# Regrouping the layer-0 modulation weight loads into long runs over the Y and raw pools, with the remaining gate blocks issued at fixed tile counts

A Trainium2 kernel in Tile, reviewed for correctness before it was run.

## The reference

~~~python
import math
import jax, jax.numpy as jnp
from jax import lax
import numpy as np
D_MODEL = 2048
BATCH = 1
SEQ = 128
DEPTH = 2
DEC_BATCH = 1
DEC_SEQ = 256
PAST_LEN = 128
GRID_W = 64
D_MIX = D_MODEL
N_MIXERS = 4
D_BRANCH = D_MIX // N_MIXERS
N_FFT_GROUPS = 4
FFT_GROUP = D_BRANCH // N_FFT_GROUPS
POOL_WINDOWS = (2, 4, 8, 16)
POOL_GROUP = D_BRANCH // len(POOL_WINDOWS)
N_ATT_HEADS = 4
DIFF_HEAD = D_BRANCH // (2 * N_ATT_HEADS)
QK_DIM = 2 * DIFF_HEAD
V_DIM = 2 * DIFF_HEAD
N_FREQ = DIFF_HEAD // 4
CONV_WIDTH = 31
ROPE_BASE = 10000.0
EPS = 1e-6
Q_BLOCK = 128
N_IN_CHUNKS = 11
D_IN_PROJ = N_IN_CHUNKS * D_BRANCH
kernel_name = 'hybrid_diffusion_parallel_mixer_step'
def rmsnorm(x, g):
    xf = x.astype(jnp.float32)
    y = xf * lax.rsqrt(jnp.mean(xf * xf, axis=-1, keepdims=True) + EPS)
    return (y * g.astype(jnp.float32)).astype(x.dtype)
def layernorm(x, g, b):
    xf = x.astype(jnp.float32)
    mu = jnp.mean(xf, axis=-1, keepdims=True)
    var = jnp.mean(jnp.square(xf - mu), axis=-1, keepdims=True)
    y = (xf - mu) * lax.rsqrt(var + EPS)
    return (y * g.astype(jnp.float32) + b.astype(jnp.float32)).astype(x.dtype)
def axial_rope_tables(rows):
    t_row = jnp.repeat(jnp.arange(rows), GRID_W).astype(jnp.float32)
    t_col = jnp.tile(jnp.arange(GRID_W), rows).astype(jnp.float32)
    inv = ROPE_BASE ** (-jnp.arange(N_FREQ, dtype=jnp.float32) / N_FREQ)
    ang = jnp.stack([t_row[:, None] * inv, t_col[:, None] * inv], axis=1)
    return jnp.cos(ang), jnp.sin(ang)
def apply_rope(x, cos, sin):
    xs = x.astype(jnp.float32).reshape(x.shape[:-1] + (2, 2, N_FREQ))
    x1, x2 = xs[..., 0, :], xs[..., 1, :]
    cs, sn = cos[:, None], sin[:, None]
    y = jnp.stack([x1 * cs - x2 * sn, x2 * cs + x1 * sn], axis=-2)
    return y.reshape(x.shape).astype(x.dtype)
def fourier_mix(u, w_f):
    b, s, _ = u.shape
    uf = u.astype(jnp.float32).reshape(b, s, N_FFT_GROUPS, FFT_GROUP)
    mixed = jnp.fft.fft2(uf, axes=(1, 3), norm='ortho').real
    return mixed.reshape(b, s, D_BRANCH).astype(u.dtype) @ w_f
def pool_mix(u, w_pool, pool_scale):
    b, s, _ = u.shape
    uf = u.astype(jnp.float32)
    cs = jnp.pad(jnp.cumsum(uf, axis=1), ((0, 0), (1, 0), (0, 0)))
    t = jnp.arange(s)
    outs = []
    for gi, w in enumerate(POOL_WINDOWS):
        lo = jnp.clip(t - w // 2, 0, s)
        hi = jnp.clip(t - w // 2 + w, 0, s)
        sl = slice(gi * POOL_GROUP, (gi + 1) * POOL_GROUP)
        csg = cs[..., sl]
        mean = (csg[:, hi] - csg[:, lo]) / (hi - lo).astype(jnp.float32)[:, None]
        outs.append(mean - uf[..., sl])
    pooled = jnp.stack(outs, axis=2).astype(u.dtype)
    mixed = jnp.einsum('bsgc,gcd->bsgd', pooled, w_pool)
    return mixed.reshape(b, s, D_BRANCH) * pool_scale
def conv_module(a, g_glu, dw, dw_b, ln_g, ln_b, w_pw):
    u = a * jax.nn.sigmoid(g_glu)
    pad = CONV_WIDTH // 2
    y = lax.conv_general_dilated(u, dw[:, None, :].astype(u.dtype), window_strides=(1,),
                                 padding=[(pad, pad)], dimension_numbers=('NWC', 'WIO', 'NWC'),
                                 feature_group_count=D_BRANCH) + dw_b
    y = jax.nn.silu(layernorm(y, ln_g, ln_b))
    return y @ w_pw
def diff_attention(q, k, v, lam):
    b, h, sq = q.shape[:3]
    nblk = sq // Q_BLOCK
    qb = jnp.moveaxis(q.reshape(b, h, nblk, Q_BLOCK, 2, DIFF_HEAD), 2, 0)
    def block(qi):
        s = jnp.einsum('bhqmd,bhkmd->bhmqk', qi, k,
                       preferred_element_type=jnp.float32) * (DIFF_HEAD ** -0.5)
        p = jax.nn.softmax(s, axis=-1)
        att = p[:, :, 0] - lam * p[:, :, 1]
        return jnp.einsum('bhqk,bhkv->bhqv', att.astype(v.dtype), v)
    ob = lax.map(block, qb)
    return jnp.moveaxis(ob, 0, 2).reshape(b, h, sq, V_DIM)
def trunk_layer(x, cvec, l, p, rope=None, ctx_k=None, ctx_v=None):
    b, s, _ = x.shape
    shift, scale, gate = jnp.split(jax.nn.silu(cvec) @ p['w_mod'][l] + p['b_mod'][l], 3, axis=-1)
    h = rmsnorm(x, p['norm_g'][l]) * (1 + scale) + shift
    (f_x, f_g, p_x, p_g, q, k, v, a_g, c_a, c_b, c_g) = jnp.split(h @ p['w_in'][l], N_IN_CHUNKS, axis=-1)
    y_f = fourier_mix(f_x, p['w_fourier'][l]) * jax.nn.silu(f_g)
    y_p = pool_mix(p_x, p['w_pool'][l], p['pool_scale'][l]) * jax.nn.silu(p_g)
    y_c = conv_module(c_a, c_b, p['conv_dw'][l], p['conv_dw_b'][l], p['conv_ln_g'][l],
                      p['conv_ln_b'][l], p['w_conv_pw'][l]) * jax.nn.silu(c_g)
    q = q.reshape(b, s, N_ATT_HEADS, 2, DIFF_HEAD).transpose(0, 2, 1, 3, 4)
    k = k.reshape(b, s, N_ATT_HEADS, 2, DIFF_HEAD).transpose(0, 2, 1, 3, 4)
    v = v.reshape(b, s, N_ATT_HEADS, V_DIM).transpose(0, 2, 1, 3)
    lam_init = 0.8 - 0.6 * math.exp(-0.3 * l)
    lq1, lk1, lq2, lk2 = p['diff_lambda'][l].astype(jnp.float32)
    lam = jnp.exp(jnp.sum(lq1 * lk1)) - jnp.exp(jnp.sum(lq2 * lk2)) + lam_init
    if rope is None:
        o = diff_attention(q, k, v, lam)
    else:
        cos, sin = rope
        k_all = jnp.concatenate([ctx_k, apply_rope(k, cos, sin)], axis=2)
        v_all = jnp.concatenate([ctx_v, v], axis=2)
        o = diff_attention(apply_rope(q, cos, sin), k_all, v_all, lam)
    o = rmsnorm(o, p['subln_g'][l]) * (1 - lam_init)
    y_a = o.transpose(0, 2, 1, 3).reshape(b, s, D_BRANCH) * jax.nn.silu(a_g)
    y = jnp.concatenate([y_f, y_p, y_a, y_c], axis=-1) @ p['w_out'][l]
    return x + gate * y, k, v
def setup_inputs(seed: int = 0) -> dict:
    key = jax.random.key(seed)
    ks = jax.random.split(key, 24)
    f32 = jnp.float32
    def nrm(k, shape, scale=1.0):
        return jax.random.normal(k, shape, f32) * scale
    return {
        'x_prompt': nrm(ks[0], (BATCH, SEQ, D_MODEL)),
        'x_sample': nrm(ks[1], (DEC_BATCH, DEC_SEQ, D_MODEL)),
        'cache_k': nrm(ks[2], (DEC_BATCH, DEPTH, N_ATT_HEADS, PAST_LEN, QK_DIM)),
        'cache_v': nrm(ks[3], (DEC_BATCH, DEPTH, N_ATT_HEADS, PAST_LEN, V_DIM)),
        'c': nrm(ks[4], (DEC_BATCH, D_MODEL)),
        'c_ctx': nrm(ks[5], (D_MODEL,)),
        'norm_g': 1.0 + nrm(ks[6], (DEPTH, D_MODEL), 0.02),
        'w_mod': nrm(ks[7], (DEPTH, D_MODEL, 3 * D_MODEL), 0.3 * D_MODEL ** -0.5),
        'b_mod': nrm(ks[8], (DEPTH, 3 * D_MODEL), 0.02),
        'w_in': nrm(ks[9], (DEPTH, D_MODEL, D_IN_PROJ), D_MODEL ** -0.5),
        'w_fourier': nrm(ks[10], (DEPTH, D_BRANCH, D_BRANCH), D_BRANCH ** -0.5),
        'w_pool': nrm(ks[11], (DEPTH, len(POOL_WINDOWS), POOL_GROUP, POOL_GROUP), POOL_GROUP ** -0.5),
        'pool_scale': 1.0 + nrm(ks[12], (DEPTH, D_BRANCH), 0.02),
        'diff_lambda': nrm(ks[13], (DEPTH, 4, DIFF_HEAD), 0.1),
        'subln_g': 1.0 + nrm(ks[14], (DEPTH, V_DIM), 0.02),
        'conv_dw': nrm(ks[15], (DEPTH, CONV_WIDTH, D_BRANCH), CONV_WIDTH ** -0.5),
        'conv_dw_b': nrm(ks[16], (DEPTH, D_BRANCH), 0.02),
        'conv_ln_g': 1.0 + nrm(ks[17], (DEPTH, D_BRANCH), 0.02),
        'conv_ln_b': nrm(ks[18], (DEPTH, D_BRANCH), 0.02),
        'w_conv_pw': nrm(ks[19], (DEPTH, D_BRANCH, D_BRANCH), D_BRANCH ** -0.5),
        'w_out': nrm(ks[20], (DEPTH, D_MIX, D_MODEL), D_MIX ** -0.5),
        'final_g': 1.0 + nrm(ks[21], (D_MODEL,), 0.02),
    }
def reference(x_prompt, x_sample, cache_k, cache_v, c, c_ctx, norm_g, w_mod, b_mod, w_in,
              w_fourier, w_pool, pool_scale, diff_lambda, subln_g, conv_dw, conv_dw_b,
              conv_ln_g, conv_ln_b, w_conv_pw, w_out, final_g):
    p = {'norm_g': norm_g, 'w_mod': w_mod, 'b_mod': b_mod, 'w_in': w_in, 'w_fourier': w_fourier,
         'w_pool': w_pool, 'pool_scale': pool_scale, 'diff_lambda': diff_lambda,
         'subln_g': subln_g, 'conv_dw': conv_dw, 'conv_dw_b': conv_dw_b, 'conv_ln_g': conv_ln_g,
         'conv_ln_b': conv_ln_b, 'w_conv_pw': w_conv_pw, 'w_out': w_out}
    x = x_prompt
    ctx_keys, ctx_vals = [], []
    for l in range(DEPTH):
        x, k, v = trunk_layer(x, c_ctx, l, p)
        ctx_keys.append(k.reshape(k.shape[:3] + (QK_DIM,)))
        ctx_vals.append(v)
    y_prompt = rmsnorm(x, final_g)
    new_cache_k = jnp.stack(ctx_keys, axis=1)
    new_cache_v = jnp.stack(ctx_vals, axis=1)
    rows = x_sample.shape[1] // GRID_W
    rope = axial_rope_tables(rows)
    x = x_sample
    for l in range(DEPTH):
        ck = cache_k[:, l]
        ctx_k = ck.reshape(ck.shape[:3] + (2, DIFF_HEAD))
        x, _, _ = trunk_layer(x, c[:, None, :], l, p, rope, ctx_k, cache_v[:, l])
    y_sample = rmsnorm(x, final_g)
    return (y_prompt, y_sample, new_cache_k, new_cache_v)
_drawn_inputs = setup_inputs
def setup_inputs(seed=0):
    import zlib
    import numpy as np
    out = dict(_drawn_inputs(seed))
    spreads = {}
    factors = {'cache_k': 2.92,
     'norm_g': 2.841,
     'pool_scale': 8.0,
     'diff_lambda': 8.0,
     'subln_g': 51.129,
     'conv_dw_b': 8.0,
     'conv_ln_g': 57.681,
     'conv_ln_b': 57.628,
     'final_g': 7.462}
    for name, (base, spread) in spreads.items():
        noise = np.random.default_rng([zlib.crc32(name.encode()), seed]).standard_normal(out[name].shape)
        drawn = base * np.exp(spread * noise) if base else spread * noise
        out[name] = __import__('jax').numpy.asarray(drawn.astype(out[name].dtype))
    for name, factor in factors.items():
        out[name] = (out[name] * factor).astype(out[name].dtype)
    return out
~~~

## The kernel before

This version passed the check below.

Parts that the change does not touch are left out, as marked.

~~~python
import math
from contextlib import ExitStack
import concourse.bass as bass
import concourse.tile as tile
from concourse import mybir
from concourse._compat import with_exitstack
F32 = mybir.dt.float32
F32R = mybir.dt.float32r
AF = mybir.ActivationFunctionType
ALU = mybir.AluOpType
AX = mybir.AxisListType
P = 128
D = 2048
SEQ = 128
DEC = 256
NT = SEQ + DEC
DEPTH = 2
KC = D // P
BR = 512
NIN = 11 * BR
GRID_W = 64
EPS = 1e-6
WINDOWS = (2, 4, 8, 16)
CONV_W = 31
TB = NT // P
NC = P // 2 + 1
F_X, F_G, P_X, P_G, Q_, K_, V_, A_G, C_A, C_B, C_G = range(11)
Y_F, Y_P, Y_A, Y_C = range(4)
VEC_EARLY = [("c_ctx", KC), ("c", KC), ("norm_g", DEPTH * KC), ("b_mod", DEPTH * 3 * KC)]
VEC_LATE = [("final_g", KC), ("dw_b", 8), ("ln_g", 8), ("ln_b", 8), ("pscale", 8), ("subln", DEPTH),
            ("dw", DEPTH * CONV_W * 4)]
CONST_PARTS = VEC_EARLY + [
# ... lines 33 to 43 left out
CONST_OFF = {}
# ... lines 45 to 48 left out
CONST_COLS = _o
# ... lines 50 to 55 left out
):
    nc = tc.nc
    PRIO = 1000
    PE0, PE1, DV0, DV1 = 78, 45, 61, 34
    NS, NG = 5, 2
    WF, WP, WQ, WC = 3, 2, 3, 0
    YC1, YC2, YC3, YT = 1, 4, 1, 2
    NB1, NB2 = 2, 2
    YA = 5
    BP = 2
    WARM = 3
    one = ctx.enter_context(tc.tile_pool(name="one", bufs=1))
    big = {n: ctx.enter_context(tc.tile_pool(name="p" + n, bufs=k))
           for n, k in (("H", 8), ("X", 4), ("M", 4), ("Y", 5))}
    cvp = ctx.enter_context(tc.tile_pool(name="cvp", bufs=1))
    pbp = ctx.enter_context(tc.tile_pool(name="pbp", bufs=4))
    cap = ctx.enter_context(tc.tile_pool(name="cap", bufs=1))
    rawp = ctx.enter_context(tc.tile_pool(name="rawp", bufs=5))
    hip = ctx.enter_context(tc.tile_pool(name="hip", bufs=6))
    lop = ctx.enter_context(tc.tile_pool(name="lop", bufs=6))
    kvp = ctx.enter_context(tc.tile_pool(name="kvp", bufs=2))
    tiny = ctx.enter_context(tc.tile_pool(name="tiny", bufs=2))
    tmpp = ctx.enter_context(tc.tile_pool(name="tmpp", bufs=2))
    mmp = ctx.enter_context(tc.tile_pool(name="mmp", bufs=4, space=bass.MemoryType.PSUM))
    smp = ctx.enter_context(tc.tile_pool(name="smp", bufs=3, space=bass.MemoryType.PSUM))
    mdp = ctx.enter_context(tc.tile_pool(name="mdp", bufs=1, space=bass.MemoryType.PSUM))
    drp = ctx.enter_context(tc.tile_pool(name="drp", bufs=1, space=bass.MemoryType.DRAM))
# ... lines 83 to 86 left out
    def gtile(pool, s, shape=(P, 4, NT), dt=F32):
        return big[pool].tile(list(shape), dt, tag=pool, name=nm(s))
    def cvtile(s):
        return cvp.tile([P, 4, 432], F32, tag="cv", name=nm(s))
    def sm(s, shape=(P, 512)):
        return smp.tile(list(shape), F32, tag="sm", name=nm(s))
    def tt(out, a, b, op, eng=None):
        (eng or nc.vector).tensor_tensor(out=out, in0=a, in1=b, op=op)
    def stt(out, a, s, b, op0, op1):
        nc.vector.scalar_tensor_tensor(out=out, in0=a, scalar=s, in1=b, op0=op0, op1=op1)
    def act(out, a, func, **kw):
        nc.scalar.activation(out=out, in_=a, func=func, **kw)
    def copy_a(out, a, scale=1.0):
        nc.scalar.activation(out=out, in_=a, func=AF.Copy, scale=scale)
    cst = one.tile([P, CONST_COLS], F32, tag="cst", name="cst")
    def cview(n):
# ... lines 103 to 112 left out
    ones = one.tile([P, P], F32, tag="ones", name="ones")
# ... lines 114 to 116 left out
    eps_t = one.tile([P, 1], F32, tag="eps", name="eps_t")
    nc.vector.memset(eps_t, EPS)
    cmod = one.tile([P, KC, 32], F32, tag="cmod", name="cmod")
# ... lines 120 to 127 left out
    for g in range(4):
        xT.append(gtile("X", "xT"))
        nc.sync.dma_start(out=xT[g], in_=x_in[g])
    act(cmod[:, :, 0], cview("c_ctx"), AF.Silu)
    act(cmod[:, :, 1], cview("c"), AF.Silu)
    warm = one.tile([P, 1], F32, tag="warm", name="warm")
    ncol = cview("norm_g")
    bcol = cview("b_mod")
    xd = [drp.tile([P, 4, NT], F32, tag=f"xd{g}", name=f"xd{g}") for g in range(4)]
# ... lines 137 to 140 left out
    for g in range(4):
        sq = gtile("M", "xsq0")
        xsq.append(sq)
        act(sq[:, 0:2, :], xT[g][:, 0:2, :], AF.Square)
        if g == 0:
# ... lines 146 to 149 left out
    def late_vectors():
        nc.sync.dma_start(out=cst[:, o1:], in_=consts[:, o1:])
        nc.vector.tensor_scalar(out=cview("dw"), in0=cview("dw"), scalar1=0.5, scalar2=None, op0=ALU.mult)
    def col(n, i, k=1):
        return cview(n)[:, i:i + k]
    nlam = one.tile([P, DEPTH], F32, tag="nlam", name="nlam")
    lam_init = [0.8 - 0.6 * math.exp(-0.3 * l) for l in range(DEPTH)]
    def make_lambda():
        lbc = kvp.tile([P, DEPTH * 4 * 64], F32, tag="kv", name="lbc")
# ... lines 159 to 163 left out
        lsum = tiny.tile([P, DEPTH, 2], F32, tag="lsum", name="lsum")
        nc.vector.tensor_reduce(out=lsum, in_=lprod, axis=AX.X, op=ALU.add)
        lexp = tiny.tile([P, DEPTH, 2], F32, tag="lexp", name="lexp")
        act(lexp, lsum, AF.Exp)
        for l in range(DEPTH):
            stt(nlam[:, l:l + 1], lexp[:, l, 1:2], -lam_init[l], lexp[:, l, 0:1], ALU.add, ALU.subtract)
    prio = [None]
    def ahead():
        return tc.high_priority(offset=PRIO if prio[0] else 0)
    def halves(raw, src, fold, widths):
        flat = raw.rearrange("p a b -> p (a b)") if len(raw.shape) == 3 else raw
        hs, ls = [], []
        with ahead():
# ... lines 177 to 179 left out
        for i, w in enumerate(widths):
            hi = hip.tile([P, 512], F32R, tag="hi", name=nm("hi"))
            lo = lop.tile([P, 512], F32R, tag="lo", name=nm("lo"))
            r = flat[:, 512 * i:512 * i + w]
            with ahead():
                copy_a(hi[:, :w], r)
                tt(lo[:, :w], r, hi[:, :w].bitcast(F32), ALU.subtract)
            hs.append(hi)
            ls.append(lo)
        return hs, ls
    def wtile(src, nk=None, shape=(P, 2, 512), fold=None):
        nk = nk or shape[1]
        n = shape[2]
        raw = rawp.tile(list(shape), F32, tag="raw", name=nm("raw"))
        hs, ls = halves(raw, (raw[:, :nk], src), fold, [min(512, nk * n - o) for o in range(0, nk * n, 512)])
        def part(ts):
            def at(j, cs=slice(0, n)):
                i, o = divmod(j * n, 512)
                return ts[i][:, o + cs.start:o + cs.stop]
            return at
        return part(hs), part(ls)
    def w_src(name, l, k0, c0, nk=2, n=512):
        def rows(a):
            return a[l, k0 * P:(k0 + nk) * P, c0:c0 + n].reshape(nk, P, n).transpose(1, 0, 2)
        return packs[name].take(rows, (P, nk, n))
    AB = [one.tile([P, KC, 2, 2], F32, tag=f"AB{l}", name=f"AB{l}") for l in range(DEPTH)]
    GT = [one.tile([P, KC, 2], F32, tag=f"GT{l}", name=f"GT{l}") for l in range(DEPTH)]
    mod_ps = {}
    MOD = ("shift", "scale", "gate")
    def mod_items(l, segs, nk):
        return [(l, segs, k0, nk) for k0 in range(0, KC, nk)]
    def mod_item(l, segs, k0, nk):
        nb = sum(n for _, _, n in segs)
        w = nb * P
        if prio[0]:
            raw = rawp.tile([P, nk, nb, P], F32, tag="raw", name=nm("mraw"))
        else:
            raw = gtile("Y", "mraw", (P, nk, nb, P))
        with ahead():
            def rows(a):
                parts = []
                for kind, b0, n in segs:
                    c0 = MOD.index(kind) * D + b0 * P
                    parts.append(a[l, k0 * P:(k0 + nk) * P, c0:c0 + n * P].reshape(nk, P, n, P))
                import numpy as np
                return np.concatenate(parts, axis=2).transpose(1, 0, 2, 3)
            nc.sync.dma_start(out=raw, in_=packs["w_mod"].take(rows, (P, nk, nb, P)))
        key = (l, segs)
        if k0 == 0:
            mod_ps[key] = mdp.tile([P, 512], F32, tag="md", name=nm("mod"))
        ps = mod_ps[key]
        for j in range(nk):
            for q in range(4):
                qs = slice(32 * q, 32 * q + 32)
                nc.tensor.matmul(ps[qs, 0:nb * 32].rearrange("p (b n) -> p b n", n=32), lhsT=cmod[:, k0 + j, :],
                                 rhs=raw[:, j, :, qs], start=(k0 + j == 0), stop=(k0 + j == KC - 1))
        if k0 + nk == KC:
            del mod_ps[key]
            T = one.tile([P, 8, 32], F32, tag="S", name=nm("T"))
            nc.vector.transpose(out=T[:, 0:nb, :].rearrange("p b n -> p (b n)"), in_=ps[:, 0:nb * 32])
            o = 0
            for kind, b0, n in segs:
                mod_store(l, kind, b0, n, T[:, o:o + n, 0:2])
                o += n
    def mod_store(l, kind, b0, n, mp):
        def bc(t, o):
            return t[:, o:o + n].unsqueeze(2).to_broadcast([P, n, 2])
        bias = bc(bcol, (l * 3 + MOD.index(kind)) * KC + b0)
        if kind == "shift":
            tt(AB[l][:, b0:b0 + n, 1, :], mp, bias, ALU.add)
        elif kind == "scale":
            tt(mp, mp, bias, ALU.add)
            stt(AB[l][:, b0:b0 + n, 0, :], mp, 1.0, bc(ncol, l * KC + b0), ALU.add, ALU.mult)
        else:
            tt(GT[l][:, b0:b0 + n, :], mp, bias, ALU.add)
    def mod_group(l, k0, nk):
        return mod_items(l, (("shift", k0, nk), ("scale", k0, nk)), 4 // nk)
    def mod_wide(l, kind, k0):
        return mod_items(l, ((kind, k0, 8),), 1)
    def side_items(l, kind, b0):
        return [(l, kind, b0, k0) for k0 in range(0, KC, 2)]
    side_acc = {}
    side_pool = ["X"]
    def side_item(l, kind, b0, k0):
        pool = side_pool[0]
        key = (l, kind, b0)
        if k0 == 0:
            side_acc[key] = gtile(pool, "macc", (P, 2, 512))
        acc = side_acc[key]
        raw = gtile(pool, "sraw", (P, 2, 512))
        c0 = MOD.index(kind) * D + b0 * P
        with ahead():
            nc.sync.dma_start(out=raw, in_=w_src("w_mod", l, k0, c0))
        for j in range(2):
            for v in range(2):
                cv = cmod[:, k0 + j, v:v + 1]
                if k0 + j == 0:
                    nc.vector.tensor_scalar(out=acc[:, v, :], in0=raw[:, j, :], scalar1=cv, scalar2=None, op0=ALU.mult)
                else:
                    stt(acc[:, v, :], raw[:, j, :], cv, acc[:, v, :], ALU.mult, ALU.add)
        if k0 + 2 == KC:
            del side_acc[key]
            ps = sm("mds", (P, 2, 4, 32))
            av = acc.rearrange("p v (b n) -> p v b n", n=P)
            for v in range(2):
                for q in range(4):
                    qs = slice(32 * q, 32 * q + 32)
                    nc.tensor.matmul(ps[qs, v], lhsT=ones[:, 0:32], rhs=av[:, v, :, qs])
            T = one.tile([P, 2, 4, 32], F32, tag="S", name=nm("T"))
            nc.vector.transpose(out=T.rearrange("p v b n -> p (v b n)"), in_=ps.rearrange("p v b n -> p (v b n)"))
            mod_store(l, kind, b0, 4, T[:, :, :, 0].rearrange("p v b -> p b v"))
    fill = {"pe": [], "dve": []}
    rate = {"pe": 0.0, "dve": 0.0}
    due = {"pe": 0.0, "dve": 0.0}
    burst = {"pe": BP, "dve": 1}
    def pump(flush=False):
        step()
        for e, item in (("pe", mod_item), ("dve", side_item)):
            due[e] += rate[e]
            if fill[e] and (due[e] >= burst[e] or flush):
                n = len(fill[e]) if flush else int(due[e])
                for _ in range(min(n, len(fill[e]))):
                    due[e] -= 1.0
                    item(*fill[e].pop(0))
            if not fill[e]:
                due[e] = 0.0
    tasks = []
    def start(gen):
        tasks.append(gen)
        return gen
    def advance(gen):
        try:
            next(gen)
        except StopIteration:
            tasks.remove(gen)
    def finish(*gens):
        for gen in gens:
            while gen in tasks:
                advance(gen)
    def step():
        for gen in list(tasks):
            advance(gen)
    def share(l, units, n_side):
        n_pe = len(units) - n_side
        for i in range(n_pe):
            kind, b0 = units[i]
            if i % 2 == 0 and i + 1 < n_pe and units[i + 1] == (kind, b0 + 4):
                fill["pe"].extend(mod_wide(l, kind, b0))
            elif not (i % 2 and units[i - 1] == (kind, b0 - 4)):
                fill["pe"].extend(mod_items(l, ((kind, b0, 4),), 2))
        for kind, b0 in units[n_pe:]:
            fill["dve"].extend(side_items(l, kind, b0))
    def pe_mods(n):
        for _ in range(min(n, len(fill["pe"]))):
            mod_item(*fill["pe"].pop(0))
    def set_rate(e, tiles):
        rate[e] = len(fill[e]) / tiles
    SEG = ((0, SEQ, 0), (SEQ, NT, 1))
    def rstd_cols(src_ap, n, scale):
        s = tiny.tile([P, n], F32, tag=f"sq{n}", name=nm("sq"))
        act(s, src_ap, AF.Sqrt, scale=scale, bias=eps_t[:, 0:1])
        r = tiny.tile([P, n], F32, tag=f"rs{n}", name=nm("rs"))
        nc.vector.reciprocal(out=r, in_=s)
        return r
    def diagonal(r):
        dg = tmpp.tile([P, TB, P], F32, tag="t1", name=nm("dg"))
# ... lines 346 to 352 left out
    def token_sums(st, acc, start=True, stop=True, n=1):
        for t in range(TB):
            nc.tensor.matmul(st[:, t * n:(t + 1) * n], lhsT=acc[:, t * P:(t + 1) * P], rhs=ones[:, 0:n],
                             start=start and t == 0, stop=stop and t == TB - 1)
        return st[:, 0:TB] if n == 1 else st[:, 0:TB * n].rearrange("p (t n) -> p t n", n=n)[:, :, 0]
    def make_h(l, xT, bc, kcs, hh, hl):
        for kc in kcs:
            g, b = divmod(kc, 4)
            tmp = tmpp.tile([P, NT], F32, tag="t1", name=nm("ht"))
# ... lines 362 to 372 left out
    def main_tile(ps4, hi, lo, kcs, ah, al, start, stop):
        for j, kc in enumerate(kcs):
            g, kb = divmod(kc, 4)
            for b in range(4):
                cs = slice(b * P, (b + 1) * P)
                mm3(ps4[b][:, :NT], hi(j, cs), lo(j, cs), ah[g][:, kb, :], al[g][:, kb, :],
                    start and j == 0, stop and j == len(kcs) - 1)
    def in_chunk(l, ci, hh, hl):
        ps4 = [mmp.tile([P, 512], F32, tag="mm", name=nm("mm")) for _ in range(4)]
# ... lines 382 to 386 left out
    def v_chunk(l, hh, hl):
        ps3 = [mmp.tile([P, 512], F32, tag="mm", name=nm("mm")) for _ in range(TB)]
        for kt in range(8):
            hi, lo = wtile(w_src("w_in", l, 2 * kt, V_ * BR))
            for j in range(2):
                kc = 2 * kt + j
                g, kb = divmod(kc, 4)
                for t in range(TB):
                    ts = slice(t * P, (t + 1) * P)
                    st = kt == 0 and j == 0
                    sp = kt == 7 and j == 1
                    nc.tensor.matmul(ps3[t], lhsT=hh[g][:, kb, ts], rhs=hi(j), start=st, stop=False)
                    nc.tensor.matmul(ps3[t], lhsT=hh[g][:, kb, ts], rhs=lo(j), start=False, stop=False)
# ... lines 400 to 408 left out
    def folded_tile(l, k0):
        def rows(mirror):
            import numpy as np
            m = np.concatenate([np.arange(NC), np.arange(1, P // 2)])
            m = (P - m) % P if mirror else m
            def take(a):
                return np.stack([a[l, (k0 + j) * P + m] for j in range(2)], axis=1)
            return take
        other = rawp.tile([P, 2, 512], F32, tag="raw", name=nm("raw"))
# ... lines 418 to 420 left out
    def small_proj(name, l, src, done, wait):
        for _ in range(wait):
            yield
        ah, al = src
        wt = [folded_tile(l, 2 * kt) if name == "w_fourier" else wtile(w_src(name, l, 2 * kt, 0)) for kt in range(2)]
        for b in range(4):
            cs = slice(b * P, (b + 1) * P)
# ... lines 428 to 433 left out
    PEND = PS0 + DEC + 8
    def pbtile(t):
        return pbp.tile([P, PEND], F32, tag="pb", name=nm(t))
    UL = CONV_W // 2
    UP, US = UL, UL + SEQ + UL
    UEND = US + DEC + UL
    def glu_tanh(src, th=None):
        if th is None:
            th = gtile("M", "th")
        for b in range(4):
            act(th[:, b, :], src(b), AF.Tanh, scale=0.5)
        return th
    def glu_u(src, th):
# ... lines 447 to 455 left out
    def conv(l, u):
        y = u[:, :, 0:NT]
        n = UEND - 2 * UL
        for b in range(4):
            acc = cap.tile([P, UEND - 2 * UL], F32, tag="ca", name=nm("cacc"))
            act(acc[:, 0:n], u[:, b, 0:n], AF.Identity, scale=dwc[:, l, 0, b:b + 1], bias=col("dw_b", l * 4 + b))
            for t in range(1, CONV_W - 1):
                stt(acc[:, 0:n], u[:, b, t:t + n], dwc[:, l, t, b:b + 1], acc[:, 0:n], ALU.mult, ALU.add)
# ... lines 464 to 469 left out
    def conv_norm(l, y, hi, lo):
        s1 = tmpp.tile([P, NT], F32, tag="t1", name=nm("lsum"))
# ... lines 472 to 476 left out
        mb = tmpp.tile([P, NT], F32, tag="t1", name=nm("lmean"))
        copy_a(mb, m[:, :NT], scale=1.0 / BR)
        tt(y, y, mb.unsqueeze(1).to_broadcast([P, 4, NT]), ALU.subtract)
        sq = gtile("M", "csq")
        act(sq, y, AF.Square)
        s2 = tmpp.tile([P, NT], F32, tag="t1", name=nm("lsq"))
# ... lines 483 to 491 left out
        for b in range(4):
            act(y[:, b, :], y[:, b, :], AF.Silu, scale=col("ln_g", l * 4 + b), bias=col("ln_b", l * 4 + b))
            copy_a(hi[:, b, :], y[:, b, :])
            tt(lo[:, b, :], y[:, b, :], hi[:, b, :].bitcast(F32), ALU.subtract)
# ... lines 496 to 515 left out
    def attention(l, q, k, kctx, v, cv, mix):
        sums = tiny.tile([P, 12, 2], F32, tag="sums", name=nm("sums"))
        nmx = tiny.tile([P, 12, 2], F32, tag="nmx", name=nm("nmx"))
        ss = tiny.tile([P, 12], F32, tag="ss", name=nm("ss"))
        otok = gtile("M", "otok", (P, TB, 4, P))
        def normalize(dst, p1, p2, i, n):
            r = tiny.tile([P, n, 2], F32, tag=f"r{n}", name=nm("r"))
# ... lines 523 to 534 left out
        for m in range(2):
            nc.vector.tensor_reduce(out=nmx[:, 0:4, m], in_=sc[m], axis=AX.X, op=ALU.max)
        nc.vector.tensor_scalar(out=nmx[:, 0:4, :], in0=nmx[:, 0:4, :], scalar1=-0.125, scalar2=None, op0=ALU.mult)
        for h in range(4):
            for m in range(2):
                act(pp[:, m, h, :], sc[m][:, h, :], AF.Exp, scale=0.125, bias=nmx[:, h, m:m + 1],
                    accum_out=sums[:, h, m:m + 1])
        normalize(lambda k: pp[:, 2, k, :], lambda k: pp[:, 0, k, :], lambda k: pp[:, 1, k, :], 0, 4)
# ... lines 543 to 556 left out
        for h in range(4):
# ... lines 558 to 560 left out
            for qb in range(2):
# ... lines 562 to 568 left out
                for m in range(2):
                    nc.vector.tensor_reduce(out=nmx[:, i + qb, m:m + 1], in_=scs[qb, m][:, :NT], axis=AX.X,
                                            op=ALU.max)
                nc.vector.tensor_scalar(out=nmx[:, i + qb, :], in0=nmx[:, i + qb, :], scalar1=-0.125, scalar2=None,
                                        op0=ALU.mult)
                for m in range(2):
                    act(pt[:, qb, m, :], scs[qb, m][:, :NT], AF.Exp, scale=0.125, bias=nmx[:, i + qb, m:m + 1],
                        accum_out=sums[:, i + qb, m:m + 1])
                yield
# ... lines 578 to 588 left out
            for qb in range(2):
                for kb in range(3):
                    vv = cv[:, h, :] if kb == 0 else v[:, kb, h * P:(h + 1) * P]
                    nc.tensor.matmul(ps[:, qb, :], lhsT=aT[:, kb, qb, :], rhs=vv, start=(kb == 0), stop=(kb == 2))
            for qb in range(2):
# ... lines 594 to 596 left out
        for h in range(4):
            copy_a(otok[:, 0, h, :], otok[:, 0, h, :], scale=r[:, h:h + 1])
            for qb in range(2):
                i = 4 + 2 * h + qb
                copy_a(otok[:, 1 + qb, h, :], otok[:, 1 + qb, h, :], scale=r[:, i:i + 1])
        yield
        sg = tiny.tile([P, 1], F32, tag="sg", name=nm("sg"))
        nc.vector.tensor_scalar(out=sg, in0=col("subln", l), scalar1=1.0 - lam_init[l], scalar2=None, op0=ALU.mult)
        for h in range(4):
            ps = sm("oT")
            for t in range(TB):
                nc.tensor.transpose(ps[:, t * P:(t + 1) * P], otok[:, t, h, :], ident)
            copy_a(mix[:, h, :], ps[:, :NT], scale=sg[:, 0:1])
    def fourier(fx, fm):
        def stage_a(t):
# ... lines 612 to 615 left out
        U = gtile("Y", "u", (P, 3, 4, P))
# ... lines 617 to 622 left out
        V = gtile("Y", "fv", (P, 3, 4, P))
# ... lines 624 to 629 left out
        fh, fl = (gtile("Y", n, dt=F32R) for n in ("fmh", "fml"))
        fm.extend((fh, fl))
        for g in range(4):
            ps = sm("ft")
# ... lines 634 to 644 left out
    def pool_mix(l, px):
        E = PEND
# ... lines 647 to 670 left out
    def pool_proj(l, px, mix):
# ... lines 672 to 677 left out
        for g in range(4):
            ps = sm("pp")
            mm3(ps[:, :NT], hi(g), lo(g), ph[:, g, :], plo[:, g, :], True, True)
            copy_a(mix[:, g, :], ps[:, :NT], scale=col("pscale", l * 4 + g))
    def gate_mul(ps4, mix, yh, yl, last=False):
        sg = [pbtile("sg") for _ in range(4)]
        for b in range(4):
            act(sg[b][:, :NT], ps4[b][:, :NT], AF.Silu)
        if last:
            act(warm, sg[3][:, 0:1], AF.Square)
            act(warm, warm, AF.Sqrt, bias=eps_t[:, 0:1])
# ... lines 689 to 692 left out
    def evac4(ps4, pool, s):
# ... lines 694 to 696 left out
        return t
    stat = None
    lead = (C_B, C_A, K_, Q_)
    for l in range(DEPTH):
        if l == 0:
            groups = [(0, 1), (1, 1)] + [(k, 2) for k in range(2, KC, 2)]
            first = mod_group(0, *groups[0])
            ssq = sm("ssq")
            for g in range(4):
                for i in range(2):
                    stat = token_sums(ssq, xsq[g][:, i, :], g == 0 and i == 0, g == 3 and i == 1, P)
            dg = diagonal(rstd_cols(stat, TB, 1.0 / D))
            for it in first[:3]:
                mod_item(*it)
        else:
            dg = diagonal(rstd_cols(stat, TB, 1.0 / D))
        if l == 0:
            tile0 = [wtile(w_src("w_in", 0, 0, lead[0] * BR, 1), 1)]
        bc_ps = bcast_tokens(dg)
        if l == 0:
            mod_item(*first[3])
        bc = one.tile([P, NT], F32, tag="bs", name=nm("bcs"))
        if l:
            copy_a(bc, bc_ps[:, :NT])
        hh = [gtile("H", "hh", dt=F32R) for _ in range(4)]
        hl = [gtile("H", "hl", dt=F32R) for _ in range(4)]
        res = {}
        if l == 0:
            make_h(0, xT, bc_ps, (0,), hh, hl)
            tile0.insert(0, wtile(w_src("w_in", 0, 0, lead[1] * BR, 1), 1))
            copy_a(bc, bc_ps[:, :NT])
            at_start.close()
            acc = {}
            for gi, (k0, nk) in enumerate(groups):
                last = gi + 1 == len(groups)
                nxt = mod_wide(0, "gate", 0)[:8] if last else mod_group(0, *groups[gi + 1])
                half = len(nxt) // 2
                quota = (half, 0, half, 0) if gi else (0, half, half, 0)
                kcs = tuple(range(k0, k0 + nk))
                for ci, nq, h_next in zip(lead, quota, (False, False, False, not last)):
                    ps4 = [mmp.tile([P, 512], F32, tag="mm", name=nm("mm")) for _ in range(4)]
                    hi, lo = tile0.pop() if tile0 else wtile(w_src("w_in", 0, k0, ci * BR, nk), nk)
                    for it in nxt[:nq]:
                        mod_item(*it)
                    nxt = nxt[nq:]
                    if h_next:
                        k1, nk1 = groups[gi + 1]
                        make_h(0, xT, bc, range(k1, k1 + nk1), hh, hl)
                    main_tile(ps4, hi, lo, kcs, hh, hl, True, True)
                    if gi == 0:
                        acc[ci] = evac4(ps4, "M", "acc")
                    else:
                        for b in range(4):
                            tt(acc[ci][:, b, :], acc[ci][:, b, :], ps4[b][:, :NT], ALU.add)
                if last:
                    late_vectors()
            prio[0] = True
            in_order.close()
            make_lambda()
            fill["pe"].extend(mod_wide(0, "gate", 0)[8:] + mod_wide(0, "gate", 8))
            share(1, [(kind, b0) for b0 in range(0, KC, 4) for kind in ("shift", "scale")], NS)
            set_rate("pe", PE0)
            src = {ci: (lambda b, ci=ci: acc[ci][:, b, :]) for ci in lead}
            th = glu_tanh(src[C_B], acc[C_B])
            u = glu_u(src[C_A], th)
            k, q = acc[K_], acc[Q_]
        else:
            side_pool[0] = "X"
            set_rate("pe", PE1)
            make_h(l, xT, bc_ps, range(2), hh, hl)
            make_h(l, xT, bc, range(2, KC), hh, hl)
            ps4 = in_chunk(l, C_B, hh, hl)
            th = glu_tanh(lambda b: ps4[b][:, :NT])
            ps4b = in_chunk(l, C_A, hh, hl)
            u = glu_u(lambda b: ps4b[b][:, :NT], th)
            k = evac4(in_chunk(l, K_, hh, hl), "M", "k")
            q = evac4(in_chunk(l, Q_, hh, hl), "M", "q")
        kctx = kvp.tile([P, 4, P], F32, tag="kv", name=nm("kctx"))
        cv = kvp.tile([P, 4, P], F32, tag="kv", name=nm("cv"))
        nc.sync.dma_start(out=cv, in_=cache_v[l])
        kt = start(keys(l, k, q, kctx))
        ps3 = v_chunk(l, hh, hl)
        v = gtile("M", "v", (P, TB, 512))
        for t in range(TB):
            nc.scalar.copy(out=v[:, t, :], in_=ps3[t])
        nc.sync.dma_start(out=new_v[l], in_=v[:, 0, :])
        finish(kt)
        yh, yl = {}, {}
        def gate(ci, yi, mix, *need):
            ps4 = in_chunk(l, ci, hh, hl)
            finish(*need)
            yh[yi] = gtile("M" if yi == Y_C else "Y", "yh", dt=F32R)
            yl[yi] = gtile("M" if yi in (Y_P, Y_C) else "Y", "yl", dt=F32R)
            gate_mul(ps4, mix, yh[yi], yl[yi], yi == Y_C)
        mix_a = gtile("M", "mixa")
        at = start(attention(l, q, k, kctx, v, cv, mix_a))
        fx = evac4(in_chunk(l, F_X, hh, hl), "Y", "fx")
        fm = []
# ... lines 795 to 797 left out
        pool_mix(l, px)
        gate(A_G, Y_A, mix_a, at)
        mix_f = gtile("M", "mixf")
        mix_p = gtile("M", "mixp")
        ft = start(small_proj("w_fourier", l, fm, lambda b, ps: nc.scalar.copy(out=mix_f[:, b, :], in_=ps), WF))
        pt = start(pool_proj(l, px, mix_p))
        gate(F_G, Y_F, mix_f, ft, pt)
        set_rate("dve", (DV0, DV1)[l])
        y = conv(l, u)
        cs = [gtile("M", n, dt=F32R) for n in ("csh", "csl")]
        ct = start(conv_norm(l, y, *cs))
        gate(P_G, Y_P, mix_p, ct)
        mix_c = gtile("M", "mixc")
        ct = start(small_proj("w_conv_pw", l, cs, lambda b, ps: nc.scalar.copy(out=mix_c[:, b, :], in_=ps), WC))
        gate(C_G, Y_C, mix_c, ct)
        while any(k[0] == l for k in side_acc):
            side_item(*fill["dve"].pop(0))
        side_pool[0] = "H"
        xr = []
        for g in range(4):
            xr.append(gtile("X", "xr"))
            nc.sync.dma_start(out=xr[g], in_=x_in[g] if l == 0 else xd[g])
        xT = xr
        order = [yi * 2 + i for yi in (Y_A, Y_F, Y_P, Y_C) for i in range(2)]
        sacc = one.tile([P, NT], F32, tag="bs", name=nm("sacc"))
        final = l == DEPTH - 1
        tots = []
        def finish_block(g, b, ps, outs):
# ... lines 826 to 831 left out
            else:
                sq = tmpp.tile([P, NT], F32, tag="t1", name=nm("xsq"))
                act(sq, x, AF.Square)
                if final or kc < KC - 1:
                    tt(sacc, sacc, sq, ALU.add)
                else:
                    tots.append(token_sums(tots[0], sq, start=False))
            if final:
                copy_a(x, x, scale=col("final_g", kc))
                for t in range(TB):
                    nc.tensor.transpose(outs[t][:, b * P:(b + 1) * P], x[:, t * P:(t + 1) * P], ident)
        ots = []
        for g in range(4):
            if final and g == 3:
                break
            ps4 = [mmp.tile([P, 512], F32, tag="mm", name=nm("mm")) for _ in range(4)]
            if g < 3:
                for i, kt in enumerate(order):
                    hi, lo = wtile(w_src("w_out", l, 2 * kt, g * BR))
                    main_tile(ps4, hi, lo, (2 * kt, 2 * kt + 1), yh, yl, i == 0, i == 7)
                    pump()
            outs = [sm("otp") for _ in range(TB)] if final else None
            for b in range(4):
                if g == 3:
                    c0 = g * BR + b * P
                    for k0 in range(0, KC, 8):
                        hi, lo = wtile(w_src("w_out", l, k0, c0, 8, P), shape=(P, 8, P))
                        for j in range(8):
                            kc = k0 + j
                            mm3(ps4[b][:, :NT], hi(j), lo(j), yh[kc // 4][:, kc % 4, :],
                                yl[kc // 4][:, kc % 4, :], kc == 0, kc == KC - 1)
                        pump()
                        if b == 3 and k0 == 0:
                            tots.append(sm("st"))
                            token_sums(tots[0], sacc, stop=False)
                finish_block(g, b, ps4[b], outs)
            if not final:
                nc.sync.dma_start(out=xd[g], in_=xT[g])
            else:
                ot = gtile("H", "ot", (P, TB, BR))
                for t in range(TB):
                    nc.scalar.copy(out=ot[:, t, :], in_=outs[t])
                ots.append(ot)
        pump(flush=True)
        rate["pe"] = rate["dve"] = 0.0
        if not final:
            share(1, [("gate", b0) for b0 in range(0, KC, 4)], NG)
            pe_mods(NB1)
        if not final:
            stat = tots[1]
            pe_mods(NB2)
# ... lines 883 to 898 left out
    rest = tiny.tile([P, TB], F32, tag="rest", name="rest")
    part = token_sums(mdp.tile([P, 512], F32, tag="md", name="st"), sacc)
    nc.vector.tensor_scalar(out=rest, in0=part, scalar1=1.0 / D, scalar2=EPS, op0=ALU.mult, op1=ALU.add)
    own = tiny.tile([P, TB], F32, tag="own", name="own")
    zt = gtile("H", "zt", (P, TB, BR))
    def tokens_tile(w, kt, ts, first, last):
        hi, lo = w
        for j in range(2):
            kc = 2 * kt + j
            for t in ts:
                ah = yh[kc // 4][:, kc % 4, t * P:(t + 1) * P]
                al = yl[kc // 4][:, kc % 4, t * P:(t + 1) * P]
                nc.tensor.matmul(ps3[t], lhsT=ah, rhs=hi(j), start=first and j == 0, stop=False)
                nc.tensor.matmul(ps3[t], lhsT=ah, rhs=lo(j), start=False, stop=False)
                nc.tensor.matmul(ps3[t], lhsT=al, rhs=hi(j), start=False, stop=last and j == 1)
    def finish_tokens(t):
        z = xt[:, t, :]
# ... lines 916 to 918 left out
        s = tiny.tile([P, 1], F32, tag="sqt", name=nm("sq"))
        act(s, own[:, t:t + 1], AF.Sqrt, scale=1.0 / D, bias=rest[:, t:t + 1])
        r = tiny.tile([P, 1], F32, tag="rst", name=nm("rs"))
        nc.vector.reciprocal(out=r, in_=s)
        for g in range(4):
            if g == 1:
                copy_a(ots[g][:, t, :], ots[g][:, t, :], scale=r)
            elif g < 3:
                nc.vector.tensor_scalar(out=ots[g][:, t, :], in0=ots[g][:, t, :], scalar1=r, scalar2=None,
                                        op0=ALU.mult)
            else:
                stt(z, z, r, gb[:, 2, :], ALU.mult, ALU.mult)
            cs = slice(g * BR, (g + 1) * BR)
            dst = y_prompt[0, :, cs] if t == 0 else y_sample[0, (t - 1) * P:t * P, cs]
            nc.sync.dma_start(out=dst, in_=ots[g][:, t, :] if g < 3 else z)
    srcs = [w_src("w_out", l, 2 * kt, G * BR) for kt in order]
    ps3 = [mmp.tile([P, 512], F32, tag="mm", name=nm("mm")) for _ in range(TB)]
    ws = []
    for i, kt in enumerate(order):
        ws.append(wtile(srcs[i]))
        tokens_tile(ws[i], kt, (0, 1), i == 0, i == 7)
    for t in (0, 1):
        finish_tokens(t)
    again = (5, 6, 7, 0, 1, 2, 3, 4)
    for n, i in enumerate(again):
        w = ws[i] if n < 3 else wtile(srcs[i])
        tokens_tile(w, order[i], (2,), n == 0, n == 7)
    finish_tokens(2)
def shape_constants():
    import numpy as np
    def dft(n, s):
        k = np.arange(n)
        a = 2.0 * np.pi * ((k[:, None] * k[None, :]) % n) / n
        return np.cos(a) / math.sqrt(s), np.sin(a) / math.sqrt(s)
    parts = {"ident": np.eye(P)}
    cc, sc = dft(P, P)
    parts["cdft"] = np.concatenate([cc[:, :NC], -sc[:, 1:P // 2]], axis=1)
# ... lines 956 to 980 left out
WEIGHTS = ("w_in", "w_mod", "w_out", "w_fourier", "w_pool", "w_conv_pw")
_OUTS = [((1, SEQ, D), "float32"), ((1, DEC, D), "float32"), ((DEPTH, P, 4, SEQ), "float32"),
# ... lines 983 to 1009 left out
def kernel(**inputs):
# ... lines 1011 to 1028 left out
    args = [nc.dram_tensor(n, a.shape, f32, kind="ExternalInput").ap() for n, a in arrays.items()]
    packs = {}
    for n in WEIGHTS:
        size = i[n].size * (2 if n == "w_fourier" else 1)
        packs[n] = Pack(nc.dram_tensor(f"in_{n}_dram", (size,), f32, kind="ExternalInput").ap(), size)
    args.append(packs)
    for k, (shape, dtype) in enumerate(_OUTS):
        dt = _mybir.dt.from_np(_np.dtype(dtype))
        args.append(nc.dram_tensor(f"out_{k}_dram", shape, dt, kind="ExternalOutput").ap())
# ... lines 1038 to 1047 left out
~~~

## The change

The layer-0 modulation products read `w_mod` in larger pieces. A new `mod_run` splits the 16 contraction chunks of a four-block unit into six loads: four of three chunks and one of two chunks in the Y pool, which is idle at that stage, and a last one of two chunks in the raw pool. The opening loop uses these runs for the shift/scale groups with `nk == 2` and the first gate block. The other three gate blocks are issued as whole runs from `pump` at tile counts 3, 8 and 13, before the Y pool is needed for `fx`, which leaves only layer-1 units in the paced PE list.

~~~diff
--- before.py
+++ after.py
@@ -207,12 +207,15 @@
     mod_ps = {}
     MOD = ("shift", "scale", "gate")
     def mod_items(l, segs, nk):
         return [(l, segs, k0, nk) for k0 in range(0, KC, nk)]
-    def mod_item(l, segs, k0, nk):
+    def mod_run(l, segs):
+        parts = [(0, 3, "Y"), (3, 3, "Y"), (6, 3, "Y"), (9, 3, "Y"), (12, 2, "Y"), (14, 2, "raw")]
+        return [(l, segs) + part for part in parts]
+    def mod_item(l, segs, k0, nk, home=None):
         nb = sum(n for _, _, n in segs)
         w = nb * P
-        if prio[0]:
+        if home == "raw" or (prio[0] and not home):
             raw = rawp.tile([P, nk, nb, P], F32, tag="raw", name=nm("mraw"))
         else:
             raw = gtile("Y", "mraw", (P, nk, nb, P))
         with ahead():
@@ -252,9 +255,10 @@
             stt(AB[l][:, b0:b0 + n, 0, :], mp, 1.0, bc(ncol, l * KC + b0), ALU.add, ALU.mult)
         else:
             tt(GT[l][:, b0:b0 + n, :], mp, bias, ALU.add)
     def mod_group(l, k0, nk):
-        return mod_items(l, (("shift", k0, nk), ("scale", k0, nk)), 4 // nk)
+        segs = (("shift", k0, nk), ("scale", k0, nk))
+        return mod_run(l, segs) if nk == 2 else mod_items(l, segs, 4)
     def mod_wide(l, kind, k0):
         return mod_items(l, ((kind, k0, 8),), 1)
     def side_items(l, kind, b0):
         return [(l, kind, b0, k0) for k0 in range(0, KC, 2)]
@@ -291,10 +295,16 @@
     fill = {"pe": [], "dve": []}
     rate = {"pe": 0.0, "dve": 0.0}
     due = {"pe": 0.0, "dve": 0.0}
     burst = {"pe": BP, "dve": 1}
+    long_runs = []
+    tiles_done = [0]
     def pump(flush=False):
         step()
+        tiles_done[0] += 1
+        if long_runs and long_runs[0][0] <= tiles_done[0]:
+            for it in long_runs.pop(0)[1]:
+                mod_item(*it)
         for e, item in (("pe", mod_item), ("dve", side_item)):
             due[e] += rate[e]
             if fill[e] and (due[e] >= burst[e] or flush):
                 n = len(fill[e]) if flush else int(due[e])
@@ -728,11 +738,11 @@
             at_start.close()
             acc = {}
             for gi, (k0, nk) in enumerate(groups):
                 last = gi + 1 == len(groups)
-                nxt = mod_wide(0, "gate", 0)[:8] if last else mod_group(0, *groups[gi + 1])
+                nxt = mod_run(0, (("gate", 0, 4),)) if last else mod_group(0, *groups[gi + 1])
                 half = len(nxt) // 2
-                quota = (half, 0, half, 0) if gi else (0, half, half, 0)
+                quota = ((0, half, half, 0), (half, 0, half, 0))[gi] if gi < 2 else (len(nxt), 0, 0, 0)
                 kcs = tuple(range(k0, k0 + nk))
                 for ci, nq, h_next in zip(lead, quota, (False, False, False, not last)):
                     ps4 = [mmp.tile([P, 512], F32, tag="mm", name=nm("mm")) for _ in range(4)]
                     hi, lo = tile0.pop() if tile0 else wtile(w_src("w_in", 0, k0, ci * BR, nk), nk)
@@ -752,9 +762,10 @@
                     late_vectors()
             prio[0] = True
             in_order.close()
             make_lambda()
-            fill["pe"].extend(mod_wide(0, "gate", 0)[8:] + mod_wide(0, "gate", 8))
+            for at, b0 in ((3, 4), (8, 8), (13, 12)):
+                long_runs.append((at, mod_run(0, (("gate", b0, 4),))))
             share(1, [(kind, b0) for b0 in range(0, KC, 4) for kind in ("shift", "scale")], NS)
             set_rate("pe", PE0)
             src = {ci: (lambda b, ci=ci: acc[ci][:, b, :]) for ci in lead}
             th = glu_tanh(src[C_B], acc[C_B])
~~~

## The check

The check is the build for the chip, then a run in the instruction-level simulator with its race detector on. The run must end, and the outputs must be finite and agree with the reference within bounds. The ways it can end:

A. it passes
B. a data race: two accesses to the same memory (SBUF, PSUM or DRAM) that nothing orders, a PSUM bank conflict among them
C. a semaphore race: a wait that different increments can meet, or an increment or clear that is not ordered with a wait and can change what the wait sees
D. deadlock or hang: instructions wait on each other for ever, whether the build finds the cycle, the simulator stops, or the run times out
E. NaN or inf turns up in an output or on the way
F. wrong values: finite, but they differ from the reference by more than the check allows
G. a read of memory that was never written or still holds another tile's data, or an access out of bounds
H. the build refuses the kernel: no space, an operand or instruction that the hardware rules do not allow, or a check of the builder such as low-precision accumulation
I. the chip stops the program with an error

## The review, before the run

**Shapes and coverage.** The parts (0,3), (3,3), (6,3), (9,3), (12,2), (14,2) cover KC = 16 once. With nb = 4, three chunks are 3·4·128 = 1536 floats, exactly a Y tile (4·384). Two chunks are 1024 floats, exactly a raw tile. `start` fires at kc 0, `stop` at kc 15, and the store when `k0 + nk == KC`. Safe.

**`w_mod` packing.** Gate blocks 0, 4, 8 and 12 are each taken once and layer 1 is unchanged, so the packed total still fits. Safe.

**Opening loop.** Quotas are (0,2,2,0) for four items, (3,0,3,0) for six, then (6,0,0,0). Each run finishes before the next opens, and AB is stored before the `make_h` that reads it. The five Y tiles are consumed by matmuls straight away. Safe.

**GT[0].** All three long runs come by tile 13, long before `finish_block`. In code order this is safe.

**The `md` accumulator.** This deserves the least trust. `mdp` has `bufs=1`, and each run holds one `md` tile from its first matmul to its final transpose. Formerly every post-loop run came from one FIFO, so runs never overlapped. Now `pump` issues a long run regardless of what `fill["pe"]` has open.

The numbers:
- `share(1, ..., NS)` has 8 units, 5 on the side, so 3 go to PE. No neighbours pair up, because `units[1]` is (scale, 0). Each becomes `mod_items(..., 2)`, 8 items, 24 in all.
- The rate is 24/78 = 0.3077 with burst 2. The first burst falls at pump 7 (2.15) and issues k0 = 0 and 2 of layer-1 shift block 0. The rest come at about pumps 13, 20 and 26.
- The long run at 3 is safe, since nothing is open. At pump 8, `long_runs[0][0] <= tiles_done[0]` issues gate 8 while the shift accumulator is open with six items to come. At 13 gate 12 follows, still inside it.

Gate 8's `md` tile cannot be written until the shift tile is released, after its items at about pump 26. The scheduler may move those later items forward, so the question is whether they can get their buffers.

**Y pool, 5 slots.** Gate 8's five `mraw` tiles load and then keep every slot, because their matmuls wait for `md`. Gate 12's five come next, then `fx = evac4(in_chunk(l, F_X, hh, hl), "Y", "fx")`. First writes of a tag keep code order, so `fx` gets no slot.

**`mm` pool, 4 banks.** The four F_X accumulators stay held until `fx` is written. The chunk after F_X therefore cannot start its matmuls.

**hi/lo, 6 slots each, and raw, 5 slots.** With V at pumps 1–8 and F_X at 9–16, the blocked chunk is 17–24. Each weight tile takes two hi and two lo, so tiles 17–19 fill those pools. Gate 8 and gate 12 hold one raw slot each with their (14,2) pieces. The pump-20 items can still pass, but weight tiles 20, 21 and 22 then occupy the other three raw slots. The shift items at pump 26 use `rawp` and stand behind tiles 23–26 in tag order. Even with all five raw slots free, tiles 20–24 would fill them.

The cycle closes: gate 8 waits for `md`; `md` waits for the last shift items; those wait for raw; raw waits for hi/lo; hi/lo wait for `mm`; `mm` waits for `fx`; `fx` waits for Y, which gate 8 holds. No line drains or defers the open PE run before a long run. If the omitted pump sites shift the count, 7 and 8 are still consecutive pumps and the overlap remains.

**Races, numerics.** Semaphores come from Tile. The arithmetic and K order within each unit are unchanged. The `md` writes keep `start` once per quadrant. Nothing new there.

Chances: A 6%, B 1%, C 1%, D 86%, E 0.5%, F 1%, G 1.5%, H 2.5%, I 0.5%.

Forecast: D.

## The result

The version deadlocked.

~~~text
DeadlockException: Deadlock detected!
Tile u_1345_8095 (needed by I-8096, InstMemset from kernel.py::458) is waiting for a slot of tag 'cv' of pool 'cvp' (bufs=1); all of that tag's slots are held by u_430_2535.
Tile sraw_984_5888 (needed by I-5889, InstDMACopy from kernel.py::276) is waiting for a slot of tag 'H' of pool 'pH' (bufs=8); all of that tag's slots are held by hh_26_281, hh_27_282, hh_28_283, hh_29_284, hl_30_285, hl_31_286, hl_32_287, hl_33_288.
Tile cv_1441_8694 (needed by I-8695, InstDMACopy from kernel.py::787) is waiting for a slot of tag 'kv' of pool 'kvp' (bufs=2); all of that tag's slots are held by cv_432_2548, kctx_431_2547.
Tile mraw_538_3198 (needed by I-3199, InstDMACopy from kernel.py::229) is waiting for a slot of tag 'Y' of pool 'pY' (bufs=5); all of that tag's slots are held by mraw_491_2898, mraw_493_2913, mraw_494_2927, mraw_495_2941, mraw_496_2955.
Tile mod_492_2900 (needed by I-2901, InstMatmult from kernel.py::237) is waiting for a slot of tag 'md' of pool 'mdp' (bufs=1); all of that tag's slots are held by mod_484_2851.
Tile hi_604_3611 (needed by I-3613, InstActivation from kernel.py::100) is waiting for a slot of tag 'hi' of pool 'hip' (bufs=6); all of that tag's slots are held by hi_574_3439, hi_576_3443, hi_585_3504, hi_587_3508, hi_595_3559, hi_597_3563.
Tile mm_569_3433 (needed by I-3447, InstMatmult from kernel.py::380) is waiting for a slot of tag 'mm' of pool 'mmp' (bufs=4); all of that tag's slots are held by mm_501_2984, mm_502_2985, mm_503_2986, mm_504_2987.
Tile raw_631_3791 (needed by I-3792, InstDMACopy from kernel.py::177) is waiting for a slot of tag 'raw' of pool 'rawp' (bufs=5); all of that tag's slots are held by mraw_497_2965, mraw_544_3265, raw_603_3609, raw_615_3690, raw_624_3746.
If the tiles on a line above must be live at the same time, raise bufs= for their tag or give some of them another tag.
  line 1049, in kernel: with _tile.TileContext(nc) as tc:
~~~

## The repair

A later version passed the same check. Against the failing version:

~~~diff
--- before.py
+++ after.py
@@ -299,18 +299,20 @@
     long_runs = []
     tiles_done = [0]
     def pump(flush=False):
         step()
         tiles_done[0] += 1
         if long_runs and long_runs[0][0] <= tiles_done[0]:
             for it in long_runs.pop(0)[1]:
                 mod_item(*it)
         for e, item in (("pe", mod_item), ("dve", side_item)):
+            if e == "pe" and long_runs:
+                continue
             due[e] += rate[e]
             if fill[e] and (due[e] >= burst[e] or flush):
                 n = len(fill[e]) if flush else int(due[e])
                 for _ in range(min(n, len(fill[e]))):
                     due[e] -= 1.0
                     item(*fill[e].pop(0))
             if not fill[e]:
                 due[e] = 0.0
     tasks = []
@@ -760,19 +762,19 @@
                             tt(acc[ci][:, b, :], acc[ci][:, b, :], ps4[b][:, :NT], ALU.add)
                 if last:
                     late_vectors()
             prio[0] = True
             in_order.close()
             make_lambda()
             for at, b0 in ((3, 4), (8, 8), (13, 12)):
                 long_runs.append((at, mod_run(0, (("gate", b0, 4),))))
             share(1, [(kind, b0) for b0 in range(0, KC, 4) for kind in ("shift", "scale")], NS)
-            set_rate("pe", PE0)
+            set_rate("pe", PE0 - 13)
             src = {ci: (lambda b, ci=ci: acc[ci][:, b, :]) for ci in lead}
             th = glu_tanh(src[C_B], acc[C_B])
             u = glu_u(src[C_A], th)
             k, q = acc[K_], acc[Q_]
         else:
             side_pool[0] = "X"
             set_rate("pe", PE1)
             make_h(l, xT, bc_ps, range(2), hh, hl)
             make_h(l, xT, bc, range(2, KC), hh, hl)
~~~

## Which parts matter

Each of these was run through the same check:

- only the part of the repair at lines 308 to 308 (from `due[e] += rate[e]`) of the failing version: passed the check
- only the part of the repair at lines 769 to 769 (from `set_rate("pe", PE0)`) of the failing version: deadlocked, as before

## Why

**Code order.** `mdp` has one slot for its tag `md` (`bufs=1`). A modulation unit takes that slot at its first item (`if k0 == 0:`) and keeps it until the transpose after its last item. Before the change, all PE units after the opening loop came from one FIFO, `fill["pe"]`, so one unit closed before the next opened. The change adds a second source. `pump` issues a whole long run on `long_runs[0][0] <= tiles_done[0]`, even when a paced unit is open.

`share` leaves three layer-1 units of eight items for PE, so the rate is 24/78 = 0.3077. With burst 2, the first two items go out at pump 7 (2.15). The next two go out near pump 13, and the eighth item near pump 26. Pump 8 then opens the run for gate block 8 inside the unit from pump 7.

The tile names fit this. The tile `mod_484` holds `md`. One weight tile takes five names, 486 to 490. Then follow `mraw_491`, `mod_492`, `mraw_493` to `mraw_496`, and `mraw_497` in `rawp`. That is exactly one long run of five Y pieces and one raw piece. The pattern `mraw_538` … `mraw_544` is the next run, gate block 12.

**The cycle, in code order.**

- `mod_484` comes first and needs its remaining items, which stand later.
- `mod_492` waits for `md`, so its matmuls cannot run and the five Y slots stay with `mraw_491` to `mraw_496`.
- `mraw_538` waits for Y. By code order, `fx` stands behind that run in the same tag.
- `mm_501` to `mm_504` stay held because `evac4` cannot write `fx`. The next chunk's `mm_569` waits for them.
- That chunk's first three weight tiles (`hi_574` to `hi_597`) hold all six `hi` slots, so `hi_604` waits.
- `mraw_497`, `mraw_544`, `raw_603`, `raw_615` and `raw_624` hold all five raw slots, so `raw_631` waits.
- The last items of the unit that owns `mod_484` take raw tiles that stand behind `raw_631` in the same tag. This closes the cycle.

The lines for `u_1345`, `sraw_984` and `cv_1441` concern much later tiles. They wait on early layer-0 tiles that cannot be released, so they are effects of the cycle.

**The repair.** The cure is at line 308: `if e == "pe" and long_runs:` followed by `continue`. While a long run is outstanding, no paced PE unit is issued, and `due["pe"]` does not grow. The list empties at pump 13, and that call issues the gate 12 items before it reaches the paced list, so every `md` owner closes in code order before the next one opens. Alone, this part passed. It removes the overlap itself and does not merely hide the message.

The line `set_rate("pe", PE0 - 13)` alone deadlocked. The rate becomes 24/65 = 0.369, so the first burst falls at pump 6 and its unit is still open at pump 8. The line only restores pacing: starting at pump 13, it spreads 24 items over 65 tiles and ends near the old tile count.

**Not settled.** The `pump` calls inside `in_chunk` and `v_chunk` are left out. The pump numbers are therefore counted from the rates and agree with the names, but are not read from the code. The message does not print which middle items of `mod_484` had been scheduled; by tag order, those that stand before the held `raw_624` must have had their raw tiles written, and none of those tiles is still held. Whether a second `md` slot would also cure the deadlock was not run.

## On a chip

The build stops with this deadlock, so no program reaches a chip. The wait is a real resource conflict and no false alarm: both units write the same columns of one PSUM bank, and by the Trainium skill's page "PSUM — Partial Sum Buffer" a second accumulation group started in the same bank and quadrants clears the first group's bits, which gives wrong sums with no error. That a hand-built program sharing the bank this way would go wrong rests on that page and was not run.

## The review in hindsight

The review was right, and its mechanism agrees with the tool message. The deciding step was to ask what `fill["pe"]` has open when a long run is issued, and to put a number on it: 24/78 per pump with burst 2 places an open `md` accumulator at pump 7, one pump before the run at 8.

It then followed the chain `md`, Y, `mm`, hi/lo and raw, giving each pool its slot count. It predicted that three weight tiles fill hi/lo, and that the next three fill what the two (14,2) pieces leave of `rawp`. The message lists just that: `hi_574` to `hi_597` held, and `raw_603`, `raw_615` and `raw_624` beside `mraw_497` and `mraw_544`.

It also named what was missing, that no line drains or defers the open PE run, and the repair supplies a deferral. Its statement that the pump-20 items can still pass fits the message: by the count they stand before the held `raw_624` in the same tag, and no tile of theirs is among the held raw slots.

## What to carry to other kernels

When work that holds a single-slot accumulator from its first item to its last gains a second source of issue, check that neither source can open a unit while the other has one half done. Work out the pacing arithmetic to the exact trip, because here a unit that opened one pump earlier was enough. Then follow the blocked unit's other tiles: inputs loaded early into shared pools keep their slots and can starve the very items that would free the accumulator. Here the changed rate alone moved the first burst of the paced unit and the build still deadlocked; deferring one source until the other was empty removed it.
